# A change to a kernel

A Trainium2 kernel in raw Bass. Each change is traced through the code before it is run; then its result is given, and at the end why.

## The inputs

From the reference program:

~~~python
D_MODEL = 1024
BATCH = 1
SEQ = 512
DEPTH = 1
CONV_WIDTH = D_MODEL // 2
CONV_K = 3
GLA_HEADS = 4
GLA_DV = (D_MODEL // 2) // GLA_HEADS
GLA_DK = GLA_DV // 2
GLA_K = GLA_HEADS * GLA_DK
GLA_V = GLA_HEADS * GLA_DV
GLA_GATE_RANK = 16
GLA_TAU = 16.0
GLA_CHUNK = 64
MIX_WIDTH = CONV_WIDTH + GLA_V
IN_COLS = 3 * CONV_WIDTH + 2 * GLA_K + 2 * GLA_V + GLA_GATE_RANK
PEER_HEADS = 8
PEER_N_KEYS = 128
PEER_N_EXPERTS = PEER_N_KEYS * PEER_N_KEYS
PEER_TOPK = 16
PEER_QDIM = 256
PEER_HALF = PEER_QDIM // 2
PEER_BLOCK = 128
LN_EPS = 1e-5
RMS_EPS = 1e-6
kernel_name = "hybrid_conv_gla_peer_deepnorm_adaln"
_drawn_inputs = setup_inputs
def setup_inputs(seed: int = 0) -> dict:
    key = jax.random.key(seed)
    ks = jax.random.split(key, 20)
    beta = (8.0 * DEPTH) ** -0.25
    f32 = jnp.float32
    nrm = lambda k, shape, s: (jax.random.normal(k, shape, f32) * s)
    return {
        "x": nrm(ks[0], (BATCH, SEQ, D_MODEL), 1.0),
        "c": nrm(ks[1], (BATCH, D_MODEL), 1.0),
        "w_mod": nrm(ks[2], (D_MODEL, 6 * D_MODEL), 0.5 * D_MODEL ** -0.5),
        "b_mod": nrm(ks[3], (6 * D_MODEL,), 0.02),
        "w_in": nrm(ks[4], (D_MODEL, IN_COLS), D_MODEL ** -0.5),
        "conv_w": nrm(ks[5], (CONV_K, CONV_WIDTH), CONV_K ** -0.5),
        "gla_gate_up": nrm(ks[6], (GLA_GATE_RANK, GLA_K), GLA_GATE_RANK ** -0.5),
        "gla_gate_bias": nrm(ks[7], (GLA_K,), 0.1),
        "gla_norm_g": 1.0 + nrm(ks[8], (GLA_V,), 0.02),
        "w_out": nrm(ks[9], (MIX_WIDTH, D_MODEL), beta * MIX_WIDTH ** -0.5),
        "ln1_g": 1.0 + nrm(ks[10], (D_MODEL,), 0.02),
        "ln1_b": nrm(ks[11], (D_MODEL,), 0.02),
        "peer_wq": nrm(ks[12], (D_MODEL, PEER_HEADS * PEER_QDIM), D_MODEL ** -0.5),
        "peer_subkeys": nrm(ks[13], (PEER_HEADS, 2, PEER_N_KEYS, PEER_HALF), PEER_HALF ** -0.5),
        "peer_u": nrm(ks[14], (PEER_N_EXPERTS, D_MODEL), D_MODEL ** -0.5),
        "peer_v": nrm(ks[15], (PEER_N_EXPERTS, D_MODEL), beta),
        "ln2_g": 1.0 + nrm(ks[16], (D_MODEL,), 0.02),
        "ln2_b": nrm(ks[17], (D_MODEL,), 0.02),
    }
def setup_inputs(seed=0):
    import zlib
    import numpy as np
    out = dict(_drawn_inputs(seed))
    spreads = {}
    factors = {'gla_norm_g': 3.039, 'ln2_g': 2.868, 'ln2_b': 2.874}
    for name, (base, spread) in spreads.items():
        noise = np.random.default_rng([zlib.crc32(name.encode()), seed]).standard_normal(out[name].shape)
        drawn = base * np.exp(spread * noise) if base else spread * noise
        out[name] = __import__('jax').numpy.asarray(drawn.astype(out[name].dtype))
    for name, factor in factors.items():
        out[name] = (out[name] * factor).astype(out[name].dtype)
    return out
~~~

## The kernel

This version passes the check below. Parts that the changes do not touch are left out, as marked.

~~~python
from contextlib import ExitStack
import concourse.bass as bass
from concourse import mybir
F32 = mybir.dt.float32
U32 = mybir.dt.uint32
ALU = mybir.AluOpType
ACT = mybir.ActivationFunctionType
P = 128
LN_EPS = 1e-5
RMS_EPS = 1e-6
GLA_TAU = 16.0
CHUNK = 64
TOPK = 16
RING = 8
STEP = 2
LOWEST = -3.0e38
def build(nc, x, c, w_mod, b_mod, w_in, conv_w, gla_gate_up, gla_gate_bias, gla_norm_g, w_out,
          ln1_g, ln1_b, peer_wq, peer_subkeys, peer_u, peer_v, ln2_g, ln2_b, out):
    _, SEQ, D = x.shape
    KC = D // P
    NB = SEQ // P
    CW = conv_w.shape[1]
    CC = CW // P
    RANK, GK = gla_gate_up.shape
    GV = gla_norm_g.shape[0]
    GH = GV // P
    GP = GK // P
    DK = GK // GH
    NCH = SEQ // CHUNK
    HEADS, _, NKEYS, HALF = peer_subkeys.shape
    QD = 2 * HALF
    NG = HEADS * NB
    ALPHA = 2.0 ** 0.25
    assert NB == 4 and HALF == P and NKEYS == P
    ctx = ExitStack()
    with ctx:
        def sb(name, shape, dt=F32):
            return ctx.enter_context(nc.sbuf_tensor(name, shape, dt))
        def psum(name):
            return ctx.enter_context(nc.psum_tensor(name, [P, 1024], F32))
        def sem(name):
            return ctx.enter_context(nc.semaphore(name))
        u_ring = sb("u_ring", [P, RING, D])
        v_ring = sb("v_ring", [P, RING, D])
        x_sb = sb("x_sb", [P, NB, D])
# ... lines 46 to 48 left out
        rows = sb("rows", [P, 6 * D])
        mid = sb("mid", [P, 6656])
        gx = sb("gx", [P, 3 * 1024])
        wq_sb = sb("wq_sb", [P, KC, QD])
# ... lines 53 to 68 left out
        k_ = mid[:, 1024:2048].rearrange("p (c t) -> p c t", c=GP)
        v_ = mid[:, 2048:4096].rearrange("p (b e) -> p b e", b=NB)
        r_ = mid[:, 4096:6144].rearrange("p (h t) -> p h t", h=GH)
        glr = mid[0:RANK, 6144:6656]
        gx0, gx1, gx2 = (gx[:, 1024 * i:1024 * (i + 1)] for i in range(3))
        restart = misc[:, SEQ:2 * SEQ]
# ... lines 75 to 78 left out
        sq = gx1.rearrange("p (i t) -> p i t", i=2)
        rms = gx2.rearrange("p (i t) -> p i t", i=2)
        diag = mid[:, 0:2048].rearrange("p (s t) -> p s t", s=TOPK)
        ln_t = mid[:, 2048:3072]
        fold_tmp = mixT[:, KC - 2:KC, :].rearrange("p k t -> p (k t)")
        qT = mid[:, 4096:5120].rearrange("p (a t) -> p a t", a=2)
        sk_sb = misc[:, 0:2 * HALF].rearrange("p (a n) -> p a n", a=2)
        skT = misc[:, 2 * HALF:4 * HALF].rearrange("p (a n) -> p a n", a=2)
# ... lines 87 to 125 left out
        idx = sb("idx", [P, NB, TOPK], U32)
        mod_cols = rows[:, 0:2 * D]
        lng, lnb = rows[:, 0:D], rows[:, D:2 * D]
# ... lines 129 to 131 left out
        yps = [pa, pb]
        sps = [pd[:, 512 * i:512 * i + 256].rearrange("p (a n) -> p a n", a=2) for i in range(2)]
        s_par = sem("params_landed")
        s_bmod = sem("b_mod_landed")
# ... lines 136 to 139 left out
        s_ln2r = sem("ln2_rows_landed")
        s_wo = sem("w_out_landed")
        s_wq = sem("wq_landed")
        s_u = [sem(f"u_landed{i}") for i in range(RING)]
        s_v = [sem(f"v_landed{i}") for i in range(RING)]
        s_out = sem("out_stored")
        s_const = sem("constants_made")
        s_zero = sem("rows_zeroed")
# ... lines 148 to 177 left out
        s_x1 = sem("x1_ready")
        s_wop = sem("w_out_product_in_psum")
        s_lv = sem("ln_variance_ready")
        s_ls = sem("ln_std_ready")
        s_lnz = sem("w_out_product_read")
        s_h2 = sem("h2_ready")
        s_tp = sem("h2_transposed")
        s_tpe = sem("h2T_ready")
# ... lines 186 to 188 left out
        s_qe = sem("query_ready")
# ... lines 190 to 193 left out
        s_idx = sem("idx_ready")
        s_dot = sem("dot_done")
# ... lines 196 to 198 left out
        s_vu = sem("v_rows_used")
        s_yr = sem("y_read")
        s_fin = sem("result_ready")
        WT = 256
# ... lines 203 to 225 left out
        before = [max((m for m in range(j) if job_bank[m] == job_bank[j]), default=None) for j in range(len(jobs))]
        first_job = [min(j for j, job in enumerate(jobs) if job[0] == n) for n in range(len(tiles))]
        last_job = [max(j for j, job in enumerate(jobs) if job[0] == n) for n in range(len(tiles))]
        MT = 3 * KC
        def mod_tile(i):
            return (i, 0) if i < KC else ((i - KC) // 2, 2 * D * (1 + (i - KC) % 2))
        block = ctx.enter_context(nc.Block())
        @block.sync
        def _(sp):
            sp.dma_start(prow[0:8, :], c.rearrange("a (k p) -> (a k) p", p=P)).then_inc(s_par, 16)
            sp.dma_start(prow[8:10, :], gla_gate_bias.rearrange("(k p) -> k p", p=P)).then_inc(s_par, 16)
            sp.dma_start(prow[10:14, :], gla_norm_g.rearrange("(k p) -> k p", p=P)).then_inc(s_par, 16)
            sp.dma_start(prow[14:26, :], conv_w.rearrange("j (k p) -> (j k) p", p=P)).then_inc(s_par, 16)
            sp.wait_ge(s_zero, 1)
            sp.dma_start(rows[0:1, :], b_mod.rearrange("(a n) -> a n", a=1)).then_inc(s_bmod, 16)
            def load_mod(i):
                k, col = mod_tile(i)
                if i >= 4:
                    sp.wait_ge(s_mu, i - 3)
                sp.dma_start(m_ring[:, i % 4, :], w_mod[k * P:(k + 1) * P, col:col + 2 * D]).then_inc(s_m[i % 4], 16)
            def load_win(n):
                if n >= 4:
                    sp.wait_ge(s_job, last_job[n - 4] + 1)
                col = WT * tiles[n]
                width = min(WT, w_in.shape[1] - col)
                sp.dma_start(w_ring[:, n % 4, :, 0:width],
                             w_in[:, col:col + width].rearrange("(k p) c -> p k c", p=P)).then_inc(s_w[n % 4], 16)
            for i in range(4):
                load_mod(i)
            sp.dma_start(x_sb[:, :, :], x[0].rearrange("(b p) d -> p b d", p=P)).then_inc(s_x, 16)
            for i in range(4, KC):
                load_mod(i)
            sp.dma_start(gate_up[:, :], gla_gate_up).then_inc(s_wq, 16)
# ... lines 259 to 261 left out
            for n in range(4, len(tiles)):
# ... lines 263 to 267 left out
                if n == 7:
                    sp.wait_ge(s_mce, 1)
                    sp.dma_start(lng, ln1_g.partition_broadcast(P)).then_inc(s_lnr, 16)
                    sp.dma_start(lnb, ln1_b.partition_broadcast(P)).then_inc(s_lnr, 16)
                if n == 9:
                    sp.wait_ge(s_mu, MT)
                    sp.dma_start(wout[:, :, :], w_out.rearrange("(k p) n -> p k n", p=P)).then_inc(s_wo, 16)
            sp.wait_ge(s_o, GH)
            sp.dma_start(wq_sb[:, :, :], peer_wq[:, 0:QD].rearrange("(k p) c -> p k c", p=P)).then_inc(s_wq, 16)
            sp.dma_start(sk_sb, peer_subkeys[0].rearrange("a n d -> n a d")).then_inc(s_wq, 16)
            sp.wait_ge(s_x1, NB)
            sp.dma_start(lng, ln2_g.partition_broadcast(P)).then_inc(s_ln2r, 16)
            sp.dma_start(lnb, ln2_b.partition_broadcast(P)).then_inc(s_ln2r, 16)
            with sp.Fori(1, HEADS) as h:
                sp.wait_ge(s_ske, h)
                sp.dma_start(wq_sb[:, :, :], peer_wq[:, bass.ds(h * QD, QD)].rearrange("(k p) c -> p k c", p=P)).then_inc(s_wq, 16)
                sp.dma_start(sk_sb, peer_subkeys[bass.ds(h, 1)].rearrange("o a n d -> n (o a) d")).then_inc(s_wq, 16)
            for b in range(NB):
                sp.wait_ge(s_fin, b + 1)
                sp.dma_start(out[0, b * P:(b + 1) * P, :], x_sb[:, b, :]).then_inc(s_out, 16)
            sp.wait_ge(s_out, 16 * NB)
        @block.gpsimd
        def _(pool):
            nc.gpsimd.memset(rows[:, :], 0.0).then_inc(s_zero, 1)
            nc.gpsimd.memset(ident[:, :], 0.0)
            nc.gpsimd.memset(ones[:, :], 1.0)
            nc.gpsimd.memset(causal[:, :], 1.0)
            nc.gpsimd.memset(restart, 1.0)
            nc.gpsimd.iota(seq16[:, :], [[1, TOPK]], base=0, channel_multiplier=0,
                           allow_small_or_imprecise_dtypes=True)
            pool.drain()
            nc.gpsimd.affine_select(out=ident[:, :], in_=ident[:, :], compare_op=ALU.not_equal, fill=1.0,
                                    base=0, pattern=[[-1, P]], channel_multiplier=1)
            nc.gpsimd.affine_select(out=causal[:, :], in_=causal[:, :], compare_op=ALU.is_ge, fill=0.0,
                                    base=0, pattern=[[1, P]], channel_multiplier=-1)
            nc.gpsimd.memset(restart.rearrange("p (n t) -> p n t", t=CHUNK)[:, :, 0:1], 0.0)
            pool.drain()
            nc.gpsimd.memset(causal[0:CHUNK, CHUNK:P], 0.0).then_inc(s_const, 1)
            def gather(ring, table, idx_col, landed):
                pool.indirect_dma_start(ring, None, table[:, :],
                                        bass.IndirectOffsetOnAxis(ap=idx_col, axis=0)).then_inc(landed, 16)
            def slot(h, b, g, u=True, v=True):
                first = isinstance(g, int) and g < 2
                if u:
                    pool.wait_ge(s_idx, g + 1)
                    pool.nop(nofuse=True)
                for s in range(TOPK):
                    if u and s % STEP == 0 and not (g is 0 and s < RING):
                        pool.wait_ge(s_dot, 16 * g + s + STEP - RING)
                        pool.nop(nofuse=True)
                    if u:
                        gather(u_ring[:, s % RING, :], peer_u, idx[:, b, s:s + 1], s_u[s % RING])
                    if v and s == 0 and first:
                        pool.wait_ge(s_wop, NB)
                        pool.nop(nofuse=True)
                    if v and s % STEP == 0 and not (first and s < RING):
                        pool.wait_ge(s_vu, 16 * (g - 1) + s + STEP - RING)
                        pool.nop(nofuse=True)
                    if v:
                        gather(v_ring[:, s % RING, :], peer_v, idx[:, (b - 1) % NB, s:s + 1], s_v[s % RING])
            def times(dst, a, b):
                return nc.gpsimd.tensor_tensor(dst, a, b, ALU.mult)
            def plus(dst, a, b):
                return nc.gpsimd.tensor_tensor(dst, a, b, ALU.add)
            pool.wait_ge(s_rbe, 8)
            pool.wait_ge(s_lnr, 32)
            times(fold_tmp, lnb, scale2)
            pool.drain()
            plus(shift2, shift2, fold_tmp)
            times(scale2, scale2, lng).then_inc(s_fold, 1)
            pool.wait_ge(s_wo, 16)
            for k in range(KC):
                times(wout[:, k, :], wout[:, k, :], gate1).then_inc(s_wg, 1)
            def x1(b):
                pool.wait_ge(s_h2, b + 1)
                times(x_sb[:, b, :], x_sb[:, b, :], lng)
                pool.drain()
                plus(x_sb[:, b, :], x_sb[:, b, :], lnb).then_inc(s_x1, 1)
            x1(0)
            x1(1)
            for b in range(NB):
                slot(0, b, b, v=b > 0)
                if b < 2:
                    x1(b + 2)
            with pool.Fori(1, HEADS) as h:
                for b in range(NB):
                    slot(h, b, h * NB + b)
            slot(HEADS, 0, NG, u=False)
        @block.scalar
        def _(act):
            def copy(dst, src):
                return nc.scalar.activation(dst, src, ACT.Copy)
            act.wait_ge(s_colps, 1)
            copy(pcol[:, 0:26], bank[6][:, 0:26])
# ... lines 362 to 373 left out
            def mod_rows():
                for j in range(8):
                    act.wait_ge(s_rb, j + 1)
                    plus = 0.0 if j // 2 == 1 else 1.0
                    nc.scalar.activation(rows[:, 2 * D + 512 * j:2 * D + 512 * (j + 1)], bank[6 + j % 2],
                                         ACT.Identity, bias=plus).then_inc(s_rbe, 1)
            def gate_logs():
                zz = gx0.rearrange("p (c t) -> p c t", c=GP)
                for i in range(GP):
                    act.wait_ge(s_z, i + 1)
                    nc.scalar.activation(zz[:, i, :], bank[4 + i], ACT.Identity, bias=pcol[:, 8 + i:9 + i])
                act.drain()
                nc.scalar.activation(gx1, gx0, ACT.Abs)
                act.drain()
                nc.scalar.activation(gx1, gx1, ACT.Exp, scale=-1.0)
                act.drain()
                nc.scalar.activation(gx1, gx1, ACT.Ln, bias=1.0).then_inc(s_gs, 1)
            def gate_exps():
                act.wait_ge(s_gv, 1)
                nc.scalar.activation(gx0, gx1, ACT.Exp, scale=1.0 / GLA_TAU).then_inc(s_gs, 1)
                act.wait_ge(s_gv, 2)
                nc.scalar.activation(gx2, gx2, ACT.Exp, scale=1.0 / GLA_TAU).then_inc(s_gs, 1)
                nc.scalar.activation(gx1, gx1, ACT.Exp, scale=-1.0 / GLA_TAU).then_inc(s_gs, 1)
# ... lines 397 to 413 left out
            def square(hd):
                act.wait_ge(s_o, hd + 1)
                nc.scalar.activation(sq[:, hd % 2, :], bank[4 + hd % 2], ACT.Square).then_inc(s_sq, 1)
            def root(hd):
                act.wait_ge(s_msv, hd + 1)
                nc.scalar.activation(rms[:, hd % 2, :], rms[:, hd % 2, :], ACT.Sqrt).then_inc(s_rt, 1)
# ... lines 420 to 441 left out
            root(3)
            def ln_root(n):
                act.wait_ge(s_lv, n)
                nc.scalar.activation(std, mv[:, 1:2], ACT.Sqrt).then_inc(s_ls, 1)
            def copy_subkeys(h):
                act.wait_ge(s_skp, h + 1)
                copy(skT[:, :, :].rearrange("p a n -> p (a n)"), pc[:, 0:2 * NKEYS]).then_inc(s_ske, 1)
            def turned(b):
                act.wait_ge(s_tp, b + 1)
                copy(hT[:, :, b * P:(b + 1) * P],
                     pc[:, :].rearrange("p (k t) -> p k t", k=KC)).then_inc(s_tpe, 1)
            def query(b):
                act.wait_ge(s_qp, b + 1)
                copy(qT[:, :, b * P:(b + 1) * P],
                     pc[:, :].rearrange("p (a t) -> p a t", a=2)[:, :, 0:P]).then_inc(s_qe, 1)
            def softmax_top(g, par):
                act.wait_ge(s_top, g + 1)
                nc.scalar.activation(expo[:, par, :], top[:, par, :], ACT.Exp, bias=ntop[:, par, :],
                                     accum_out=esum[:, par, :]).then_inc(s_exp, 1)
            def slot(h, b, g, more=True, first=False):
                if first:
                    ln_root(2)
                    turned(1)
                    ln_root(3)
                    query(1)
                if more:
                    softmax_top(g + 1, (b + 1) % 2)
                if first:
                    turned(2)
                    ln_root(4)
                    query(2)
                    turned(3)
                    query(3)
                act.wait_ge(s_dot, 16 * g + 16)
                nc.scalar.activation(act_[:, b % 2, :], dots[:, b % 2, :], ACT.Gelu).then_inc(s_gel, 1)
                act.wait_ge(s_coef, g + 1)
                for s in range(TOPK):
                    if not first:
                        act.wait_ge(s_vu, 16 * (g - 1) + s + 1)
                    nc.scalar.activation(diag[:, s, :], ident[:, :], ACT.Copy,
                                         scale=coef[:, b % 2, s:s + 1]).then_inc(s_diag, 1)
            def next_head(h):
                act.wait_ge(s_qp, NB + h)
                copy(qT[:, :, :].rearrange("p a t -> p (a t)"), pc[:, :]).then_inc(s_qe, 1)
                copy_subkeys(h)
            ln_root(1)
            copy_subkeys(0)
            turned(0)
            query(0)
            softmax_top(0, 0)
            for b in range(NB):
                slot(0, b, b, first=b == 0)
                if b == 1:
                    next_head(1)
            with act.Fori(1, HEADS - 1) as h:
                for b in range(NB):
                    slot(h, b, h * NB + b)
                    if b == 1:
                        next_head(h + 1)
            for b in range(NB):
                slot(HEADS - 1, b, NG - NB + b, more=b < NB - 1)
                if b > 0:
                    ln_root(NB + b)
            ln_root(2 * NB)
        @block.vector
        def _(dve):
            dve.wait_ge(s_col, 1)
            dve.wait_ge(s_bmod, 16)
            for i in range(MT):
                k, col = mod_tile(i)
                dve.wait_ge(s_m[i % 4], 16 * (i // 4 + 1))
                acc = rows[:, col:col + 2 * D]
                nc.vector.scalar_tensor_tensor(out=acc, in0=m_ring[:, i % 4, :], scalar=siluc[:, k:k + 1],
                                               in1=acc, op0=ALU.mult, op1=ALU.add).then_inc(s_mu, 1)
# ... lines 516 to 538 left out
            def conv_job(j):
                _, kind, i = jobs[j]
                dve.wait_ge(s_job, j + 1)
                src = bank[job_bank[j]]
                if kind == "ch":
                    at_cc = next(m for m, job in enumerate(jobs) if job[1:] == ("cc", i))
                    dve.wait_ge(s_ja, read_by[at_cc][1])
                    nc.vector.tensor_tensor(uconv[:, i, :], src, cgate[:, i, :], ALU.mult).then_inc(s_jv, 1)
                    return
                y = mixT[:, i, :]
                tap = [pcol[:, 14 + CC * t + i:15 + CC * t + i] for t in range(3)]
                dve.drain()
                nc.vector.tensor_scalar(y, uconv[:, i, :], tap[2], None, ALU.mult)
                dve.drain()
                for back in (1, 2):
                    nc.vector.scalar_tensor_tensor(out=y[:, back:SEQ], in0=uconv[:, i, 0:SEQ - back],
                                                   scalar=tap[2 - back], in1=y[:, back:SEQ],
                                                   op0=ALU.mult, op1=ALU.add)
                    dve.drain()
                nc.vector.tensor_tensor(y, y, src, ALU.mult).then_inc(s_jv, 1)
            ebt = gx0.rearrange("p (c t) -> p c t", c=GP)
            def states(i):
                dve.wait_ge(s_kv, i + 1)
                kv = pb[:, :].rearrange("p (o n e) -> p n o e", o=2, e=P)
                nc.vector.tensor_copy(state[i][:, 0, :], kv[:, 0, 0, :])
                dve.drain()
                for n in range(1, NCH - 1):
                    last = nc.vector.scalar_tensor_tensor(
                        out=state[i][:, n, :], in0=state[i][:, n - 1, :],
                        scalar=ebt[:, i, CHUNK * n + CHUNK - 1:CHUNK * (n + 1)], in1=kv[:, n // 2, n % 2, :],
                        op0=ALU.mult, op1=ALU.add)
                    dve.drain() if n < NCH - 2 else last.then_inc(s_st, 1)
            def mask(hd):
                dve.wait_ge(s_at, hd + 1)
                if hd >= 2:
                    dve.wait_ge(s_o, hd - 1)
                keep = causal[:, :].bitcast(U32).unsqueeze(1).to_broadcast((P, NB, P))
                nc.vector.copy_predicated(attn[:, hd % 2], keep,
                                          bank[6 + hd % 2].rearrange("p (b t) -> p b t", b=NB)).then_inc(s_am, 1)
            def normalise(hd):
                dve.wait_ge(s_ms, hd + 1)
                nc.vector.tensor_scalar(rms[:, hd % 2, :], bank[2 + hd % 2], 1.0 / P, RMS_EPS,
                                        ALU.mult, ALU.add).then_inc(s_msv, 1)
                dve.wait_ge(s_rt, hd + 1)
                nc.vector.reciprocal(rms[:, hd % 2, :], rms[:, hd % 2, :])
                dve.drain()
                y = mixT[:, CC + hd, :]
                nc.vector.tensor_tensor(y, bank[4 + hd % 2], rms[:, hd % 2, :], ALU.mult)
                dve.drain()
                nc.vector.scalar_tensor_tensor(out=y, in0=y, scalar=pcol[:, 10 + hd:11 + hd], in1=r_[:, hd, :],
                                               op0=ALU.mult, op1=ALU.mult).then_inc(s_mix, 1)
# ... lines 590 to 604 left out
            normalise(3)
            for j in range(conv + 8, conv + 12):
                conv_job(j)
            def standardise(n, dst):
                for i in range(2):
                    nc.vector.bn_stats(stats[:, i, :], ln_t[:, 512 * i:512 * (i + 1)])
                dve.drain()
                nc.vector.bn_aggr(mv, stats)
                dve.drain()
                nc.vector.tensor_scalar(mv[:, 1:2], mv[:, 1:2], LN_EPS, None, ALU.add).then_inc(s_lv, 1)
                dve.wait_ge(s_ls, n)
                nc.vector.reciprocal(rstd, std)
                dve.drain()
                nc.vector.tensor_scalar(dst, ln_t, mv[:, 0:1], rstd, ALU.subtract, ALU.mult)
                dve.drain()
            def front(b):
                dve.wait_ge(s_wop, b + 1)
                nc.vector.scalar_tensor_tensor(out=ln_t, in0=x_sb[:, b, :], scalar=ALPHA, in1=yps[(b + 1) % 2][:, :],
                                               op0=ALU.mult, op1=ALU.add).then_inc(s_lnz, 1)
                dve.drain()
                standardise(b + 1, x_sb[:, b, :])
                nc.vector.tensor_tensor(h2[:, b, :], x_sb[:, b, :], scale2, ALU.mult)
                dve.drain()
                nc.vector.tensor_tensor(h2[:, b, :], h2[:, b, :], shift2, ALU.add).then_inc(s_h2, 1)
            def top16(values, best_, where, rest_):
                nc.vector.max(best_[:, 0:8], values)
                dve.drain()
                nc.vector.max_index(where[:, 0:8], best_[:, 0:8], values)
                last = nc.vector.match_replace(out=rest_, in_to_replace=best_[:, 0:8], in_values=values,
                                               imm_value=LOWEST)
                dve.drain()
                nc.vector.max(best_[:, 8:16], rest_)
                dve.drain()
                nc.vector.max_index(where[:, 8:16], best_[:, 8:16], rest_)
                return last
            def select(g, b):
                par = b % 2
                dve.wait_ge(s_sc, g + 1)
                dve.nop(nofuse=True)
                for p in range(2):
                    last = top16(sps[par][:, p, :], best[:, p, :], besti[:, p, :], rest[:, p, :])
                last.then_inc(s_scr, 1)
                dve.drain()
                nc.vector.tensor_tensor(cand, best[:, 0, :].unsqueeze(2).to_broadcast((P, TOPK, TOPK)),
                                        best[:, 1, :].unsqueeze(1).to_broadcast((P, TOPK, TOPK)), ALU.add)
                nc.vector.tensor_copy(bestf, besti)
                dve.drain()
                top16(cand.rearrange("p a b -> p (a b)"), top[:, par, :], pos, cand2.rearrange("p a b -> p (a b)"))
                nc.vector.tensor_scalar(ntop[:, par, :], top[:, par, 0:1], -1.0, None, ALU.mult).then_inc(s_top, 1)
                dve.drain()
                nc.vector.tensor_scalar(part[:, :, 0], pos, 4, None, ALU.logical_shift_right)
                nc.vector.tensor_scalar(part[:, :, 1], pos, TOPK - 1, None, ALU.bitwise_and)
                dve.drain()
                nc.vector.tensor_copy(partf, part)
                dve.drain()
                whole = (P, TOPK, 2, TOPK)
                nc.vector.tensor_tensor(pick, seq16[:, :].unsqueeze(1).unsqueeze(1).to_broadcast(whole),
                                        partf.unsqueeze(3).to_broadcast(whole), ALU.is_equal)
                dve.drain()
                nc.vector.tensor_tensor(pick, pick, bestf.unsqueeze(1).to_broadcast(whole), ALU.mult)
                dve.drain()
                nc.vector.tensor_reduce(keys, pick, mybir.AxisListType.X, ALU.add)
                dve.drain()
                nc.vector.scalar_tensor_tensor(out=idx[:, b, :], in0=keys[:, :, 0], scalar=float(NKEYS),
                                               in1=keys[:, :, 1], op0=ALU.mult, op1=ALU.add).then_inc(s_idx, 1)
                dve.drain()
            def add_y(g, b, into_new):
                dve.wait_ge(s_vu, 16 * g + 16)
                y = yps[b % 2][:, :]
                if into_new:
                    nc.vector.tensor_copy(yacc[:, b, :], y).then_inc(s_yr, 1)
                else:
                    nc.vector.tensor_tensor(yacc[:, b, :], yacc[:, b, :], y, ALU.add).then_inc(s_yr, 1)
            def dot(b, g, s):
                dve.wait_ge(s_u[s % RING], 16 * (2 * g + s // RING + 1))
                row = u_ring[:, s % RING, :]
                nc.vector.tensor_tensor_reduce(out=row, in0=row, in1=h2[:, b, :], scale=1.0, scalar=0.0,
                                               op0=ALU.mult, op1=ALU.add,
                                               accum_out=dots[:, b % 2, s:s + 1]).then_inc(s_dot, 1)
            def weights(b, g):
                dve.wait_ge(s_exp, g + 1)
                nc.vector.reciprocal(rsum, esum[:, b % 2, :])
                dve.drain()
                dve.wait_ge(s_gel, g + 1)
                nc.vector.scalar_tensor_tensor(out=coef[:, b % 2, :], in0=act_[:, b % 2, :], scalar=rsum,
                                               in1=expo[:, b % 2, :], op0=ALU.mult, op1=ALU.mult).then_inc(s_coef, 1)
            def slot(h, b, g, more=True):
                if more:
                    select(g + 1, (b + 1) % NB)
                for s in range(TOPK):
                    dot(b, g, s)
                weights(b, g)
            def finish(b):
                dve.wait_ge(s_x1, b + 1)
                dve.drain()
                nc.vector.tensor_tensor(ln_t, yacc[:, b, :], gate2, ALU.mult)
                dve.drain()
                nc.vector.scalar_tensor_tensor(out=ln_t, in0=x_sb[:, b, :], scalar=ALPHA, in1=ln_t,
                                               op0=ALU.mult, op1=ALU.add)
                dve.drain()
                standardise(NB + b + 1, ln_t)
                nc.vector.tensor_tensor(ln_t, ln_t, lng, ALU.mult)
                dve.drain()
                nc.vector.tensor_tensor(x_sb[:, b, :], ln_t, lnb, ALU.add).then_inc(s_fin, 1)
            front(0)
            dve.drain()
            select(0, 0)
            front(1)
            for s in range(RING):
                dot(0, 0, s)
            front(2)
            for s in range(RING, TOPK):
                dot(0, 0, s)
            select(1, 1)
            front(3)
            weights(0, 0)
            for b in range(1, NB):
                slot(0, b, b)
                add_y(b - 1, b - 1, True)
            nc.vector.memset(yacc[:, NB - 1, :], 0.0)
            dve.drain()
            with dve.Fori(1, HEADS - 1) as h:
                for b in range(NB):
                    g = h * NB + b
                    slot(h, b, g)
                    add_y(g - 1, (b - 1) % NB, False)
            dve.wait_ge(s_ln2r, 32)
            for b in range(NB):
                g = NG - NB + b
# ... lines 734 to 740 left out
        def _(pe):
# ... lines 742 to 757 left out
            def mod_rows():
                pe.wait_ge(s_mu, MT)
                for j in range(8):
                    if j >= 2:
                        pe.wait_ge(s_rbe, j - 1)
                    nc.tensor.matmul(bank[6 + j % 2], ones[:, :], rows[:, 2 * D + 512 * j:2 * D + 512 * (j + 1)],
                                     start=True, stop=True).then_inc(s_rb, 1)
            def gates():
                pe.wait_ge(s_wq, 16)
                pe.wait_ge(s_ja, 1)
                for i in range(GP):
                    nc.tensor.matmul(bank[4 + i], gate_up[:, i * P:(i + 1) * P], glr, start=True,
                                     stop=True).then_inc(s_z, 1)
            def project(j):
                n, kind, i = jobs[j]
# ... lines 773 to 793 left out
            def turn_keys():
                pe.wait_ge(s_gv, 3)
                kl = gx2.rearrange("p (c t) -> p c t", c=GP)
                for i in range(GP):
                    for b in range(NB):
                        mm = nc.tensor.transpose(bank[4 + i][:, b * P:(b + 1) * P], kl[:, i, b * P:(b + 1) * P],
                                                 ident[:, :])
                    mm.then_inc(s_klp, 1)
# ... lines 802 to 818 left out
            def scores_of(hd):
                i, lo = hd // 2, DK * (hd % 2)
                if hd >= 2:
                    pe.wait_ge(s_am, hd - 1)
                for b in range(NB):
                    mm = nc.tensor.matmul(bank[6 + hd % 2][:, b * P:(b + 1) * P],
                                          k_[lo:lo + DK, i, b * P:(b + 1) * P],
                                          q_[lo:lo + DK, i, b * P:(b + 1) * P], start=True, stop=True)
                mm.then_inc(s_at, 1)
# ... lines 828 to 844 left out
            def mean_square(hd):
                pe.wait_ge(s_sq, hd + 1)
                if hd < 2:
                    pe.wait_ge(s_st, GP)
                else:
                    pe.wait_ge(s_msv, hd - 1)
                nc.tensor.matmul(bank[2 + hd % 2], ones[:, :], sq[:, hd % 2, :], start=True, stop=True).then_inc(s_ms, 1)
            for j in range(n_attn):
                project(j)
# ... lines 854 to 882 left out
            for j in range(conv + 8, conv + 12):
                project(j)
            def scores(g, b):
                if not (isinstance(g, int) and g < 2):
                    pe.wait_ge(s_scr, g - 1)
                for p in range(2):
                    mm = nc.tensor.matmul(sps[b % 2][:, p, :], qT[:, p, b * P:(b + 1) * P], skT[:, p, :],
                                          start=True, stop=True)
                mm.then_inc(s_sc, 1)
            def subkeys(h):
                pe.wait_ge(s_wq, 16 * (2 * h + 3))
                for p in range(2):
                    mm = nc.tensor.transpose(pc[:, NKEYS * p:NKEYS * (p + 1)], sk_sb[:, p, :], ident[:, :])
                mm.then_inc(s_skp, 1)
            def mix(b, halves=(0, 1)):
                if b >= 2:
                    pe.wait_ge(s_lnz, b - 1)
                for half in halves:
                    for n, k in enumerate([*range(CC, KC), *range(CC)]):
                        if b == 0 and half == 0 and n == 0:
                            pe.wait_ge(s_mix, GH)
                            pe.wait_ge(s_jv, counts["v"] - 2)
                        if b == 0 and half == 0 and n == KC - 2:
                            pe.wait_ge(s_jv, counts["v"])
                        if b == 0 and half == 0:
                            pe.wait_ge(s_wg, k + 1)
                        mm = nc.tensor.matmul(yps[(b + 1) % 2][:, 512 * half:512 * (half + 1)], mixT[:, k, b * P:(b + 1) * P],
                                              wout[:, k, 512 * half:512 * (half + 1)], start=n == 0, stop=n == KC - 1)
                if 1 in halves:
                    mm.then_inc(s_wop, 1)
            def front(b):
                pe.wait_ge(s_h2, b + 1)
                if b > 0:
                    pe.wait_ge(s_qe, b)
                for k in range(KC):
                    mm = nc.tensor.transpose(pc[:, k * P:(k + 1) * P], h2[:, b, k * P:(k + 1) * P], ident[:, :])
                mm.then_inc(s_tp, 1)
                pe.wait_ge(s_tpe, b + 1)
                for p in range(2):
                    for k in range(KC):
                        mm = nc.tensor.matmul(pc[:, 512 * p:512 * p + P], wq_sb[:, k, p * P:(p + 1) * P],
                                              hT[:, k, b * P:(b + 1) * P], start=k == 0, stop=k == KC - 1)
                mm.then_inc(s_qp, 1)
                pe.wait_ge(s_qe, b + 1)
                scores(b, b)
            def next_query(h, p):
                if p == 0:
                    pe.wait_ge(s_wq, 16 * (2 * h + 3))
                    pe.wait_ge(s_ske, h)
                for k in range(KC):
                    mm = nc.tensor.matmul(pc[:, 512 * p:512 * (p + 1)], wq_sb[:, k, p * P:(p + 1) * P],
                                          hT[:, k, :], start=k == 0, stop=k == KC - 1)
                if p == 1:
                    mm.then_inc(s_qp, 1)
                    pe.wait_ge(s_qe, NB + h)
                    subkeys(h)
            def weigh(g, b):
                if not (isinstance(g, int) and g < 2):
                    pe.wait_ge(s_yr, g - 1)
                for s in range(TOPK):
                    pe.wait_ge(s_diag, 16 * g + s + 1)
                    pe.wait_ge(s_v[s % RING], 16 * (2 * g + s // RING + 1))
                    for half in range(2):
                        mm = nc.tensor.matmul(yps[b % 2][:, 512 * half:512 * (half + 1)], diag[:, s, :],
                                              v_ring[:, s % RING, 512 * half:512 * (half + 1)],
                                              start=s == 0, stop=s == TOPK - 1)
                    mm.then_inc(s_vu, 1)
            mix(0)
            subkeys(0)
            mix(1, halves=(0,))
            pe.wait_ge(s_ske, 1)
            front(0)
            mix(1, halves=(1,))
            mix(2)
            front(1)
            mix(3)
            front(2)
            front(3)
            for b in range(1, NB):
                if b == 2:
                    pe.wait_ge(s_ske, 2)
                if b >= 2:
                    scores(b + 2, (b + 2) % NB)
                weigh(b - 1, b - 1)
                if b == 1:
                    next_query(1, 0)
                    next_query(1, 1)
            with pe.Fori(1, HEADS - 1) as h:
                for b in range(NB):
                    g = h * NB + b
                    if b == 2:
                        pe.wait_ge(s_ske, h + 2)
                    scores(g + 2, (b + 2) % NB)
                    weigh(g - 1, (b - 1) % NB)
                    if b < 2:
                        next_query(h + 1, b)
            for b in range(NB):
                g = NG - NB + b
                if b < 2:
                    scores(g + 2, b + 2)
                weigh(g - 1, (b - 1) % NB)
            weigh(NG - 1, NB - 1)
_INS = ["x", "c", "w_mod", "b_mod", "w_in", "conv_w", "gla_gate_up", "gla_gate_bias", "gla_norm_g", "w_out",
        "ln1_g", "ln1_b", "peer_wq", "peer_subkeys", "peer_u", "peer_v", "ln2_g", "ln2_b"]
def kernel(**inputs):
# ... lines 988 to 992 left out
    for name in _INS:
        a = np.ascontiguousarray(inputs[name])
        arrays[f"in_{name}"] = a
        args.append(nc.dram_tensor(f"in_{name}", a.shape, mybir.dt.from_np(a.dtype), kind="ExternalInput").ap())
    args.append(nc.dram_tensor("out_0", inputs["x"].shape, F32, kind="ExternalOutput").ap())
# ... lines 998 to 1001 left out
~~~

## The check

Each version is built for the chip and then run in the instruction-level simulator with its race detector on. The run must end, and the outputs must be finite and agree with the reference within bounds. A version can fail by a data race, a semaphore race, a deadlock, NaN or inf, wrong values, a read of memory that it has not written, or a refusal by the build. The simulator fills memory that was never written with NaN and refuses most reads of bytes that still belong to an earlier tile.

## Change 1, to the kernel above

~~~diff
--- before.py
+++ after.py
@@ -79,7 +79,7 @@
         sq = gx1.rearrange("p (i t) -> p i t", i=2)
         rms = gx2.rearrange("p (i t) -> p i t", i=2)
         diag = mid[:, 0:2048].rearrange("p (s t) -> p s t", s=TOPK)
-        ln_t = mid[:, 2048:3072]
+        ln_ts = [mid[:, 2048:3072], mid[:, 5120:6144]]
         fold_tmp = mixT[:, KC - 2:KC, :].rearrange("p k t -> p (k t)")
         qT = mid[:, 4096:5120].rearrange("p (a t) -> p a t", a=2)
         sk_sb = misc[:, 0:2 * HALF].rearrange("p (a n) -> p a n", a=2)
@@ -236,8 +236,6 @@
             sp.dma_start(prow[8:10, :], gla_gate_bias.rearrange("(k p) -> k p", p=P)).then_inc(s_par, 16)
             sp.dma_start(prow[10:14, :], gla_norm_g.rearrange("(k p) -> k p", p=P)).then_inc(s_par, 16)
             sp.dma_start(prow[14:26, :], conv_w.rearrange("j (k p) -> (j k) p", p=P)).then_inc(s_par, 16)
-            sp.wait_ge(s_zero, 1)
-            sp.dma_start(rows[0:1, :], b_mod.rearrange("(a n) -> a n", a=1)).then_inc(s_bmod, 16)
             def load_mod(i):
                 k, col = mod_tile(i)
                 if i >= 4:
@@ -252,6 +250,8 @@
                              w_in[:, col:col + width].rearrange("(k p) c -> p k c", p=P)).then_inc(s_w[n % 4], 16)
             for i in range(4):
                 load_mod(i)
+            sp.wait_ge(s_zero, 1)
+            sp.dma_start(rows[0:1, :], b_mod.rearrange("(a n) -> a n", a=1)).then_inc(s_bmod, 16)
             sp.dma_start(x_sb[:, :, :], x[0].rearrange("(b p) d -> p b d", p=P)).then_inc(s_x, 16)
             for i in range(4, KC):
                 load_mod(i)
@@ -275,13 +275,14 @@
             sp.wait_ge(s_o, GH)
             sp.dma_start(wq_sb[:, :, :], peer_wq[:, 0:QD].rearrange("(k p) c -> p k c", p=P)).then_inc(s_wq, 16)
             sp.dma_start(sk_sb, peer_subkeys[0].rearrange("a n d -> n a d")).then_inc(s_wq, 16)
-            sp.wait_ge(s_x1, NB)
-            sp.dma_start(lng, ln2_g.partition_broadcast(P)).then_inc(s_ln2r, 16)
-            sp.dma_start(lnb, ln2_b.partition_broadcast(P)).then_inc(s_ln2r, 16)
+            sp.wait_ge(s_qe, NB)
             with sp.Fori(1, HEADS) as h:
                 sp.wait_ge(s_ske, h)
                 sp.dma_start(wq_sb[:, :, :], peer_wq[:, bass.ds(h * QD, QD)].rearrange("(k p) c -> p k c", p=P)).then_inc(s_wq, 16)
                 sp.dma_start(sk_sb, peer_subkeys[bass.ds(h, 1)].rearrange("o a n d -> n (o a) d")).then_inc(s_wq, 16)
+            sp.wait_ge(s_x1, NB)
+            sp.dma_start(lng, ln2_g.partition_broadcast(P)).then_inc(s_ln2r, 16)
+            sp.dma_start(lnb, ln2_b.partition_broadcast(P)).then_inc(s_ln2r, 16)
             for b in range(NB):
                 sp.wait_ge(s_fin, b + 1)
                 sp.dma_start(out[0, b * P:(b + 1) * P, :], x_sb[:, b, :]).then_inc(s_out, 16)
@@ -306,8 +307,11 @@
             def gather(ring, table, idx_col, landed):
                 pool.indirect_dma_start(ring, None, table[:, :],
                                         bass.IndirectOffsetOnAxis(ap=idx_col, axis=0)).then_inc(landed, 16)
+            def gather_u(b, s):
+                gather(u_ring[:, s % RING, :], peer_u, idx[:, b, s:s + 1], s_u[s % RING])
+            def gather_v(b, s):
+                gather(v_ring[:, s % RING, :], peer_v, idx[:, b, s:s + 1], s_v[s % RING])
             def slot(h, b, g, u=True, v=True):
-                first = isinstance(g, int) and g < 2
                 if u:
                     pool.wait_ge(s_idx, g + 1)
                     pool.nop(nofuse=True)
@@ -316,15 +320,12 @@
                         pool.wait_ge(s_dot, 16 * g + s + STEP - RING)
                         pool.nop(nofuse=True)
                     if u:
-                        gather(u_ring[:, s % RING, :], peer_u, idx[:, b, s:s + 1], s_u[s % RING])
-                    if v and s == 0 and first:
-                        pool.wait_ge(s_wop, NB)
-                        pool.nop(nofuse=True)
-                    if v and s % STEP == 0 and not (first and s < RING):
+                        gather_u(b, s)
+                    if v and s % STEP == 0:
                         pool.wait_ge(s_vu, 16 * (g - 1) + s + STEP - RING)
                         pool.nop(nofuse=True)
                     if v:
-                        gather(v_ring[:, s % RING, :], peer_v, idx[:, (b - 1) % NB, s:s + 1], s_v[s % RING])
+                        gather_v((b - 1) % NB, s)
             def times(dst, a, b):
                 return nc.gpsimd.tensor_tensor(dst, a, b, ALU.mult)
             def plus(dst, a, b):
@@ -343,12 +344,28 @@
                 times(x_sb[:, b, :], x_sb[:, b, :], lng)
                 pool.drain()
                 plus(x_sb[:, b, :], x_sb[:, b, :], lnb).then_inc(s_x1, 1)
+            slot(0, 0, 0, v=False)
+            pool.wait_ge(s_wop, NB)
+            pool.nop(nofuse=True)
+            for s in range(RING):
+                gather_v(0, s)
+            pool.wait_ge(s_idx, 2)
+            pool.nop(nofuse=True)
+            for s in range(TOPK):
+                if s % STEP == 0:
+                    pool.wait_ge(s_dot, 16 + s + STEP - RING)
+                    pool.nop(nofuse=True)
+                gather_u(1, s)
+                if s < RING:
+                    if s % STEP == 0:
+                        pool.wait_ge(s_vu, s + STEP)
+                        pool.nop(nofuse=True)
+                    gather_v(0, s + RING)
             x1(0)
             x1(1)
-            for b in range(NB):
-                slot(0, b, b, v=b > 0)
-                if b < 2:
-                    x1(b + 2)
+            for b in range(2, NB):
+                slot(0, b, b)
+                x1(b)
             with pool.Fori(1, HEADS) as h:
                 for b in range(NB):
                     slot(h, b, h * NB + b)
@@ -458,28 +475,21 @@
                 act.wait_ge(s_top, g + 1)
                 nc.scalar.activation(expo[:, par, :], top[:, par, :], ACT.Exp, bias=ntop[:, par, :],
                                      accum_out=esum[:, par, :]).then_inc(s_exp, 1)
-            def slot(h, b, g, more=True, first=False):
-                if first:
-                    ln_root(2)
-                    turned(1)
-                    ln_root(3)
-                    query(1)
-                if more:
-                    softmax_top(g + 1, (b + 1) % 2)
-                if first:
-                    turned(2)
-                    ln_root(4)
-                    query(2)
-                    turned(3)
-                    query(3)
+            def gelu(b, g):
                 act.wait_ge(s_dot, 16 * g + 16)
                 nc.scalar.activation(act_[:, b % 2, :], dots[:, b % 2, :], ACT.Gelu).then_inc(s_gel, 1)
+            def diagonals(b, g):
                 act.wait_ge(s_coef, g + 1)
                 for s in range(TOPK):
-                    if not first:
+                    if g is not 0:
                         act.wait_ge(s_vu, 16 * (g - 1) + s + 1)
                     nc.scalar.activation(diag[:, s, :], ident[:, :], ACT.Copy,
                                          scale=coef[:, b % 2, s:s + 1]).then_inc(s_diag, 1)
+            def slot(b, g, more=True):
+                if more:
+                    softmax_top(g + 1, (b + 1) % 2)
+                gelu(b, g)
+                diagonals(b, g)
             def next_head(h):
                 act.wait_ge(s_qp, NB + h)
                 copy(qT[:, :, :].rearrange("p a t -> p (a t)"), pc[:, :]).then_inc(s_qe, 1)
@@ -489,17 +499,28 @@
             turned(0)
             query(0)
             softmax_top(0, 0)
-            for b in range(NB):
-                slot(0, b, b, first=b == 0)
+            ln_root(2)
+            gelu(0, 0)
+            ln_root(3)
+            turned(1)
+            query(1)
+            diagonals(0, 0)
+            softmax_top(1, 1)
+            ln_root(4)
+            for b in range(2, NB):
+                turned(b)
+                query(b)
+            for b in range(1, NB):
+                slot(b, b)
                 if b == 1:
                     next_head(1)
             with act.Fori(1, HEADS - 1) as h:
                 for b in range(NB):
-                    slot(h, b, h * NB + b)
+                    slot(b, h * NB + b)
                     if b == 1:
                         next_head(h + 1)
             for b in range(NB):
-                slot(HEADS - 1, b, NG - NB + b, more=b < NB - 1)
+                slot(b, NG - NB + b, more=b < NB - 1)
                 if b > 0:
                     ln_root(NB + b)
             ln_root(2 * NB)
@@ -605,7 +626,7 @@
             normalise(3)
             for j in range(conv + 8, conv + 12):
                 conv_job(j)
-            def standardise(n, dst):
+            def standardise(n, ln_t, dst):
                 for i in range(2):
                     nc.vector.bn_stats(stats[:, i, :], ln_t[:, 512 * i:512 * (i + 1)])
                 dve.drain()
@@ -617,15 +638,18 @@
                 dve.drain()
                 nc.vector.tensor_scalar(dst, ln_t, mv[:, 0:1], rstd, ALU.subtract, ALU.mult)
                 dve.drain()
+            def add_x(b):
+                dve.wait_ge(s_wop, b + 1)
+                nc.vector.scalar_tensor_tensor(out=ln_ts[b % 2], in0=x_sb[:, b, :], scalar=ALPHA,
+                                               in1=yps[(b + 1) % 2][:, :],
+                                               op0=ALU.mult, op1=ALU.add).then_inc(s_lnz, 1)
+                dve.drain()
             def front(b):
-                dve.wait_ge(s_wop, b + 1)
-                nc.vector.scalar_tensor_tensor(out=ln_t, in0=x_sb[:, b, :], scalar=ALPHA, in1=yps[(b + 1) % 2][:, :],
-                                               op0=ALU.mult, op1=ALU.add).then_inc(s_lnz, 1)
-                dve.drain()
-                standardise(b + 1, x_sb[:, b, :])
+                standardise(b + 1, ln_ts[b % 2], x_sb[:, b, :])
                 nc.vector.tensor_tensor(h2[:, b, :], x_sb[:, b, :], scale2, ALU.mult)
                 dve.drain()
                 nc.vector.tensor_tensor(h2[:, b, :], h2[:, b, :], shift2, ALU.add).then_inc(s_h2, 1)
+                dve.drain()
             def top16(values, best_, where, rest_):
                 nc.vector.max(best_[:, 0:8], values)
                 dve.drain()
@@ -695,6 +719,7 @@
                     dot(b, g, s)
                 weights(b, g)
             def finish(b):
+                ln_t = ln_ts[b % 2]
                 dve.wait_ge(s_x1, b + 1)
                 dve.drain()
                 nc.vector.tensor_tensor(ln_t, yacc[:, b, :], gate2, ALU.mult)
@@ -702,23 +727,31 @@
                 nc.vector.scalar_tensor_tensor(out=ln_t, in0=x_sb[:, b, :], scalar=ALPHA, in1=ln_t,
                                                op0=ALU.mult, op1=ALU.add)
                 dve.drain()
-                standardise(NB + b + 1, ln_t)
+                standardise(NB + b + 1, ln_t, ln_t)
                 nc.vector.tensor_tensor(ln_t, ln_t, lng, ALU.mult)
                 dve.drain()
                 nc.vector.tensor_tensor(x_sb[:, b, :], ln_t, lnb, ALU.add).then_inc(s_fin, 1)
+            add_x(0)
             front(0)
-            dve.drain()
             select(0, 0)
+            add_x(1)
             front(1)
-            for s in range(RING):
+            for s in range(TOPK):
                 dot(0, 0, s)
+            weights(0, 0)
+            add_x(2)
+            add_x(3)
             front(2)
-            for s in range(RING, TOPK):
-                dot(0, 0, s)
             select(1, 1)
             front(3)
-            weights(0, 0)
-            for b in range(1, NB):
+            for s in range(RING):
+                dot(1, 1, s)
+            select(2, 2)
+            for s in range(RING, TOPK):
+                dot(1, 1, s)
+            weights(1, 1)
+            add_y(0, 0, True)
+            for b in range(2, NB):
                 slot(0, b, b)
                 add_y(b - 1, b - 1, True)
             nc.vector.memset(yacc[:, NB - 1, :], 0.0)
@@ -936,10 +969,10 @@
                     mm.then_inc(s_qp, 1)
                     pe.wait_ge(s_qe, NB + h)
                     subkeys(h)
-            def weigh(g, b):
+            def weigh(g, b, experts=range(TOPK)):
                 if not (isinstance(g, int) and g < 2):
                     pe.wait_ge(s_yr, g - 1)
-                for s in range(TOPK):
+                for s in experts:
                     pe.wait_ge(s_diag, 16 * g + s + 1)
                     pe.wait_ge(s_v[s % RING], 16 * (2 * g + s // RING + 1))
                     for half in range(2):
@@ -954,19 +987,20 @@
             front(0)
             mix(1, halves=(1,))
             mix(2)
+            mix(3)
             front(1)
-            mix(3)
+            pe.wait_ge(s_lnz, NB)
+            weigh(0, 0, range(RING))
             front(2)
             front(3)
-            for b in range(1, NB):
+            weigh(0, 0, range(RING, TOPK))
+            next_query(1, 0)
+            next_query(1, 1)
+            for b in range(2, NB):
                 if b == 2:
                     pe.wait_ge(s_ske, 2)
-                if b >= 2:
-                    scores(b + 2, (b + 2) % NB)
+                scores(b + 2, (b + 2) % NB)
                 weigh(b - 1, b - 1)
-                if b == 1:
-                    next_query(1, 0)
-                    next_query(1, 1)
             with pe.Fori(1, HEADS - 1) as h:
                 for b in range(NB):
                     g = h * NB + b
~~~

### Trace

1. The hunks, in order.
- `ln_t` becomes `ln_ts`, at mid 2048:3072 and mid 5120:6144.
- SP: the `b_mod` load moves behind four `load_mod` calls. The head loop now waits `s_qe` >= 4 and runs before the ln2 loads, which still wait `s_x1` >= 4.
- Pool: `gather_u` and `gather_v` are split out, the `first` exemption goes, head 0 slots 0 and 1 are written by hand, and `x1` moves later.
- ACT: `slot` is split into `gelu` and `diagonals`, with a new order at the start.
- DVE: `add_x` is split from `front`, with a new start order; `standardise` takes its buffer.
- PE: `weigh` takes an expert range, `mix(3)` comes before `front(1)`, and weigh(0,0) is split around `front(2)` and `front(3)`.

2. b_mod. Is row 0 written before use? SP waits `s_zero`, then loads, and DVE waits `s_bmod` 16 before its first accumulate. Loads i=0..3 need no `s_mu`; load 4, which needs `s_mu` >= 1, comes after the b_mod issue. This closes.

3. Does mid 5120:6144 hold anything live? `qT` ends at 5120 and `glr` starts at 6144. The range is `r_` heads 2 and 3, last read by DVE in `normalise(3)`. `add_x(1)` comes later on DVE, with drains between and behind `s_wop` >= 2. The scratch of `select` is declared in lines left out, so an alias there cannot be judged. Among the printed names nothing overlaps.

4. Lifetime of the ln buffers. add_x(0), front(0) use buffer 0; add_x(1), front(1) use buffer 1. After weights(0,0), add_x(2) writes buffer 0 and add_x(3) buffer 1, then front(2) and front(3) read them. Every earlier reader is done and drained. `add_x` ends in a drain before `bn_stats`. `front` now also ends in a drain.

5. PSUM pa and pb. mix(0) fills pb and mix(1) pa. mix(2) refills pb after `s_lnz` >= 1, and mix(3) refills pa after `s_lnz` >= 2, which add_x(1) gives. Could weigh(0,0) overwrite pa before add_x(3) reads it? `pe.wait_ge(s_lnz, NB)` stands before it and closes this. weigh(1,1) writes pb later, so the same wait covers it. Between the halves of weigh(0,0), `front` uses pc and pd only. start is at s=0 and stop at s=15, so the group in pa stays open and undisturbed; a `start` in other banks clears no bits of pa, as the Trainium skill's PSUM page limits it to the written bank.

6. Start on DVE, ACT and PE. add_x(0) needs wop 1; front(0) needs ls 1, given by ln_root(1). PE subkeys(0) gives skp 1, ACT copies, and PE front(0) meets turned(0), query(0), giving sc 1. DVE select(0,0) gives top 1 and idx 1. PE mix(1) second half gives wop 2, then add_x(1) gives lnz 2, and front(1) meets ln_root(2), which follows softmax_top(0,0). PE mix(2), mix(3) give wop 4. DVE does 16 dots; Pool's u waits at s=8..14 are dot 2..8, which advance. ACT gelu(0,0) sees dot 16 and weights(0,0) gives coef 1. add_x(2), add_x(3) give lnz 4.

7. ln_root(3) follows gelu(0,0), waits lv 3, and DVE reaches it with no need of ACT after gelu(0,0). Then turned(1), query(1) pair with PE front(1), whose needs (h2 2, qe 1) are met; it gives sc 2. DVE select(1,1) gives top 2, idx 2. ACT diagonals(0,0) needs only coef 1, since `g is not 0` is false for g=0. softmax_top(1,1) meets top 2, and ln_root(4) meets front(3). No cycle.

8. Pool against PE. After slot 0, Pool waits wop 4, which guards `wout` as the old wait did, and gathers v 0..7. PE weighs 0..7 with diag 1..8 and `s_v` 16, giving vu 8, before it needs h2 3. Pool then takes idx 2. At s=0 it waits dot 10, and vu 2 before expert 8; ring slot 0 was released at vu 1 and slot 1 at vu 2. At s=6 it waits dot 16 and vu 8, which PE reached before front(2). At s=8 it waits dot 18, so DVE must do dots (1,1,0..1), whose rows are already issued. Last, s=14 waits dot 24. `s_v` for 8..15 is 32 as `weigh` expects.

9. PE front(2) needs h2 3 and qe 2, and its scores(2,2) need scr 1. front(3) needs h2 4, and its scores(3,3) need scr 2, from select(1,1), which precedes front(3) on DVE. ACT serves both pairs after ln_root(4). Each query answer is awaited before pc is rewritten.

10. DVE second group. Eight dots, select(2,2) on sc 3, eight dots, weights(1,1). That needs exp 2 (step 7) and gel 2: ACT slot(1,1) first takes softmax_top(2,0) on top 3, already given, then gelu on dot 32. Is `expo` parity 0 still read then? ACT passed coef 1, so weights(0,0) is done. `top` parity 1 is rewritten by select(3,3) only after exp 2. `dots` parity 0 is rewritten after gel 1. These close.

11. diagonals(1,1) waits vu s+1 before rewriting each diag slot; PE finishes 8..15 after front(3) without further ACT work beyond query(3). add_y(0) meets vu 16. PE next_query(1) waits wq 80: 16 + 32 + 32, and SP issued the last pair after qe 4 and ske 1. Are `wq_sb` and `sk_sb` free? qe 4 follows all four query products, and ske 1 follows the transpose. next_head(1) on ACT follows diagonals(1,1), satisfied by vu 16. `qT` and `skT` are rewritten after scores(3,3), as qp 5 is later on PE.

12. Pool slot(0,2,2), without exemption: u at s=0 waits dot 26, v waits vu 10, covering old experts 8 and 9 of group 0. At s=8 v waits 18, from weigh(1,1), which needs ske 2, scr 3 and diag 17, all reachable. s=14 waits 24. Slot 3 starts at vu 26. The loop from g=4 matches the former counts. select(4,0) rewrites `idx[:, 0]` after vu 16 was seen in add_y(0), so its gathers are over.

13. x1 order: x1(0), x1(1), x1(2), x1(3), each counted once, with h2 long met. DVE no longer reads those x rows until `finish`, which waits `s_x1`. Pool's late reads of `lng` are guarded by SP's `s_x1` >= 4.

14. ln2 late: SP's last trip h=7 waits ske 7, from next_head(6) in ACT's loop trip 5. DVE's wait for ln2r 32 stands before the last head, so no earlier work depends on it. `HEADS` loads still reach PE in time, and `finish` reads the rows only after 32.

15. Forecast. No printed wait forms a cycle and no buffer is rewritten early. The riskiest new access is weigh(0,0) into pa after mix(3), closed by `pe.wait_ge(s_lnz, NB)`; next is mid 5120:6144, disjoint from all printed live ranges, with unseen scratch as the remaining doubt. A pass is expected.

Verdict before the run: it passes the check (chance of passing: 84 in 100).

### Result

The version passed the check.

## Why change 1 passed

A near version failed with a data race:

~~~text
RaceCondition: Single-core race (core 0)
READ(wq_sb) without proper synchronization with prior op WRITE(wq_sb) that updates wq_landed to 64, but this READ only waited on wq_landed >= 48. The prior op is SDMA packets on HWDGE queue of SP (qSPDynamicHW) engines 0,1,2,3,4,5,6,7,8,9,10,11,12,13,14,15 (#49 on engine 0).
Prior Instruction I-144 :  SP DMACopy out=[dt.float32@wq_sb_set:[[2048, 128], [256, 8], [1, 256]], R64[SP_bcreg0_lo:SP_bcreg0_hi]] in=[dt.float32@in_peer_wq_set:R[SP_tmp_142][[2048, 128], [262144, 8], [1, 256]], R64[SP_bcreg0_lo:SP_bcreg0_hi]] queue=qSPDynamicHW mode=Copy oob_is_err=True cce_op=AluOpType.bypass single_packet=False ant_dge_precooked=True  update:S[wq_landed]+=16
[cut]
~~~

From that version to this one:

~~~diff
--- before.py
+++ after.py
@@ -276,4 +276,5 @@
             sp.dma_start(wq_sb[:, :, :], peer_wq[:, 0:QD].rearrange("(k p) c -> p k c", p=P)).then_inc(s_wq, 16)
             sp.dma_start(sk_sb, peer_subkeys[0].rearrange("a n d -> n a d")).then_inc(s_wq, 16)
+            sp.wait_ge(s_qe, NB)
             with sp.Fori(1, HEADS) as h:
                 sp.wait_ge(s_ske, h)
~~~

The change moves `sp.wait_ge(s_x1, NB)` behind the head loop, so it no longer guards the refill of `wq_sb`. Before the change it did so indirectly. `x1(3)` followed Pool slot 1, whose v gathers waited for `s_vu` up to 8, and PE reached `weigh(0, 0)` only after `front(3)`, the last head-0 reader.

The loop's own `sp.wait_ge(s_ske, h)` needs only `s_ske` >= 1 on its first trip. ACT raises that in `copy_subkeys(0)`, before `front(0)` multiplies by `wq_sb`. The line that holds is `sp.wait_ge(s_qe, NB)`. `query(b)` waits `s_qp` >= b+1, which rises with the last matmul of the query product in `front(b)`, so `s_qe` = 4 means all four query products have read head 0's weights.

The near version differs only by lacking that line. Its message names SP's copy from `in_peer_wq` taking `wq_landed` to 64 against a read covered only to 48. 16 + 32 = 48 is the head-0 count awaited by `subkeys(0)`, and 64 is the first load of the loop. The reader is likely a matmul in one of the `front` calls; the cut message does not name it.

The deciding rule comes from the code and the message: a DMA refill of a buffer that matmuls read must be ordered after the completion of the last of those matmuls.

On a chip. No chip run of this version is shown, and a pass in the simulator leaves that open.

The trace in hindsight. The forecast was right. Step 11 decided it: "qe 4 follows all four query products" is the fact whose absence the near run punishes. Step 15 picked `weigh(0, 0)` into `pa` and mid 5120:6144 as the riskiest accesses; both close, but the proven weak spot was the `wq_sb` refill. Step 3 left the aliases of the select scratch open, and step 8 took `s_wop` as the guard of `wout` though that buffer's declaration is left out. The pass settles both doubts for this simulator run.

To carry over. When a wait is moved behind loads that refill a shared buffer, list every reader it ordered indirectly, and check that a remaining wait counts completion of the last one; here `s_ske` >= 1 covers the subkey transpose but not the four query products.
